# Reordering of the Tensor engine's work at the end of the output projection, around the router logits and the hand-back of the last weight chunks

A Trainium2 kernel in raw Bass, reviewed for correctness before it was run.

## The reference

~~~python
import jax, jax.numpy as jnp
from jax import lax
import numpy as np
D_MODEL = 2048
BATCH = 1
SEQ = 256
DEPTH = 1
CHUNK = 64
EPS = 1e-6
D_LRU = 1024
LRU_BLOCKS = 16
LRU_BLOCK = D_LRU // LRU_BLOCKS
CONV_W = 4
LRU_C = 8.0
N_HEADS = 16
N_KV = 4
Q_PER_KV = N_HEADS // N_KV
HEAD_DIM = 64
D_ATTN = N_HEADS * HEAD_DIM
D_KV = N_KV * HEAD_DIM
WINDOW = 128
WIN_CHUNKS = WINDOW // CHUNK
ROT_DIM = HEAD_DIM // 4
ROPE_THETA = 500000.0
D_IN = 2 * D_LRU + D_ATTN + 2 * D_KV
D_MIX = D_LRU + D_ATTN
N_GROUPS = 4
EXPERTS_PER_GROUP = 8
N_EXPERTS = N_GROUPS * EXPERTS_PER_GROUP
TOP_K = 2
D_EXPERT = 512
D_PLE = 256
kernel_name = "hymba_rglru_swa_hiermoe_block"
F32 = jnp.float32
NEG = -1e30
def rmsnorm(x, g):
    xf = x.astype(F32)
    y = xf * lax.rsqrt(jnp.mean(xf * xf, axis=-1, keepdims=True) + EPS) * g.astype(F32)
    return y.astype(x.dtype)
def causal_conv(x, w, b):
    c = x.shape[-1]
    y = lax.conv_general_dilated(x, w.reshape(CONV_W, 1, c).astype(x.dtype), window_strides=(1,),
                                 padding=[(CONV_W - 1, 0)], dimension_numbers=('NWC', 'WIO', 'NWC'),
                                 feature_group_count=c)
    return y + b.astype(x.dtype)
def rg_lru(xc, w_a, b_a, w_i, b_i, lam):
    bsz, s, _ = xc.shape
    xb = xc.reshape(bsz, s, LRU_BLOCKS, LRU_BLOCK)
    r = jax.nn.sigmoid(jnp.einsum('bshi,hij->bshj', xb, w_a).reshape(bsz, s, D_LRU).astype(F32) + b_a.astype(F32))
    i = jax.nn.sigmoid(jnp.einsum('bshi,hij->bshj', xb, w_i).reshape(bsz, s, D_LRU).astype(F32) + b_i.astype(F32))
    log_a = -LRU_C * r * jax.nn.softplus(-lam.astype(F32))
    a = jnp.exp(log_a)
    u = jnp.sqrt(-jnp.expm1(2.0 * log_a)) * (i * xc.astype(F32))
    def combine(left, right):
        a1, b1 = left
        a2, b2 = right
        return a1 * a2, a2 * b1 + b2
    _, h = lax.associative_scan(combine, (a, u), axis=1)
    return h.astype(xc.dtype)
def partial_rope(x, positions):
    half = ROT_DIM // 2
    inv_freq = ROPE_THETA ** (-jnp.arange(0, ROT_DIM, 2, dtype=F32) / ROT_DIM)
    ang = positions.astype(F32)[..., None] * inv_freq
    cos = jnp.cos(ang)[:, :, None, :].astype(x.dtype)
    sin = jnp.sin(ang)[:, :, None, :].astype(x.dtype)
    x1, x2, rest = x[..., :half], x[..., half:ROT_DIM], x[..., ROT_DIM:]
    return jnp.concatenate([x1 * cos - x2 * sin, x2 * cos + x1 * sin, rest], axis=-1)
def shift_chunks(t, j):
    if j == 0:
        return t
    pad = jnp.zeros_like(t[:, :j])
    return jnp.concatenate([pad, t[:, :-j]], axis=1)
def swa_sink_attention(q, k, v, sinks):
    bsz, s = q.shape[0], q.shape[1]
    nc = s // CHUNK
    qc = q.reshape(bsz, nc, CHUNK, N_KV, Q_PER_KV, HEAD_DIM)
    kc = k.reshape(bsz, nc, CHUNK, N_KV, HEAD_DIM)
    vc = v.reshape(bsz, nc, CHUNK, N_KV, HEAD_DIM)
    offs = list(range(WIN_CHUNKS - 1, -1, -1))
    kk = jnp.concatenate([shift_chunks(kc, j) for j in offs], axis=2)
    vv = jnp.concatenate([shift_chunks(vc, j) for j in offs], axis=2)
    key_off = jnp.repeat(jnp.array(offs, dtype=jnp.int32), CHUNK)
    valid = (jnp.arange(nc, dtype=jnp.int32)[:, None] - key_off[None, :]) >= 0
    valid = valid[None, :, None, None, None, :]
    scores = jnp.einsum('bnqhgd,bnkhd->bnhgqk', qc, kk).astype(F32) * (HEAD_DIM ** -0.5)
    scores = jnp.where(valid, scores, NEG)
    sink = jnp.broadcast_to(sinks.astype(F32).reshape(1, 1, N_KV, Q_PER_KV, 1, 1), scores.shape[:-1] + (1,))
    probs = jax.nn.softmax(jnp.concatenate([scores, sink], axis=-1), axis=-1)[..., :-1]
    out = jnp.einsum('bnhgqk,bnkhd->bnqhgd', probs.astype(v.dtype), vv)
    return out.reshape(bsz, s, D_ATTN)
def hier_moe(xn, w_rg, b_rg, w_re, b_re, w1, w3, w2):
    bsz, s, d = xn.shape
    t = xn.reshape(bsz * s, d)
    n = t.shape[0]
    g_probs = jax.nn.softmax((t @ w_rg).astype(F32) + b_rg.astype(F32), axis=-1)
    g_w, g_idx = lax.top_k(g_probs, 1)
    e_logits = ((t @ w_re).astype(F32) + b_re.astype(F32)).reshape(n, N_GROUPS, EXPERTS_PER_GROUP)
    e_logits = jnp.take_along_axis(e_logits, g_idx[:, :, None], axis=1)[:, 0]
    e_top, e_idx = lax.top_k(e_logits, TOP_K)
    weights = g_w * jax.nn.softmax(e_top, axis=-1)
    expert_id = g_idx * EXPERTS_PER_GROUP + e_idx
    combine = jnp.sum(jax.nn.one_hot(expert_id, N_EXPERTS, dtype=F32) * weights[..., None], axis=1)
    out = jnp.zeros((n, d), F32)
    for e in range(N_EXPERTS):
        hdn = jax.nn.silu(t @ w1[e]) * (t @ w3[e])
        out = out + combine[:, e:e + 1] * (hdn @ w2[e]).astype(F32)
    return out.reshape(bsz, s, d).astype(xn.dtype)
def setup_inputs(seed: int = 0) -> dict:
    key = jax.random.key(seed)
    ks = iter(jax.random.split(key, 40))
    nrm = lambda shape, scale: jax.random.normal(next(ks), shape, F32) * scale
    gain = lambda shape: 1.0 + 0.02 * jax.random.normal(next(ks), shape, F32)
    a0 = jax.random.uniform(next(ks), (DEPTH, D_LRU), F32, 0.9, 0.999)
    return {
        "x": nrm((BATCH, SEQ, D_MODEL), 1.0),
        "p": nrm((DEPTH, BATCH, SEQ, D_PLE), 1.0),
        "positions": jnp.broadcast_to(jnp.arange(SEQ, dtype=jnp.int32), (BATCH, SEQ)),
        "g_mix": gain((DEPTH, D_MODEL)),
        "w_in": nrm((DEPTH, D_MODEL, D_IN), D_MODEL ** -0.5),
        "conv_w": nrm((DEPTH, CONV_W, D_LRU), CONV_W ** -0.5),
        "conv_b": nrm((DEPTH, D_LRU), 0.01),
        "w_a": nrm((DEPTH, LRU_BLOCKS, LRU_BLOCK, LRU_BLOCK), LRU_BLOCK ** -0.5),
        "b_a": nrm((DEPTH, D_LRU), 0.01),
        "w_i": nrm((DEPTH, LRU_BLOCKS, LRU_BLOCK, LRU_BLOCK), LRU_BLOCK ** -0.5),
        "b_i": nrm((DEPTH, D_LRU), 0.01),
        "lam": jnp.log(a0) - jnp.log1p(-a0),
        "g_q": gain((DEPTH, HEAD_DIM)),
        "g_k": gain((DEPTH, HEAD_DIM)),
        "sinks": nrm((DEPTH, N_HEADS), 0.5),
        "g_out_lru": gain((DEPTH, D_LRU)),
        "g_out_attn": gain((DEPTH, D_ATTN)),
        "w_out": nrm((DEPTH, D_MIX, D_MODEL), D_MIX ** -0.5),
        "g_moe": gain((DEPTH, D_MODEL)),
        "w_rg": nrm((DEPTH, D_MODEL, N_GROUPS), D_MODEL ** -0.5),
        "b_rg": nrm((DEPTH, N_GROUPS), 0.01),
        "w_re": nrm((DEPTH, D_MODEL, N_EXPERTS), D_MODEL ** -0.5),
        "b_re": nrm((DEPTH, N_EXPERTS), 0.01),
        "w1": nrm((DEPTH, N_EXPERTS, D_MODEL, D_EXPERT), D_MODEL ** -0.5),
        "w3": nrm((DEPTH, N_EXPERTS, D_MODEL, D_EXPERT), D_MODEL ** -0.5),
        "w2": nrm((DEPTH, N_EXPERTS, D_EXPERT, D_MODEL), D_EXPERT ** -0.5),
        "w_ple": nrm((DEPTH, D_PLE, D_MODEL), D_PLE ** -0.5),
        "g_ple": gain((DEPTH, D_MODEL)),
        "g_pg": gain((DEPTH, D_MODEL)),
        "w_pg": nrm((DEPTH, D_MODEL, D_MODEL), D_MODEL ** -0.5),
        "b_pg": nrm((DEPTH, D_MODEL), 0.01),
    }
def reference(x, p, positions, g_mix, w_in, conv_w, conv_b, w_a, b_a, w_i, b_i, lam, g_q, g_k, sinks,
              g_out_lru, g_out_attn, w_out, g_moe, w_rg, b_rg, w_re, b_re, w1, w3, w2,
              w_ple, g_ple, g_pg, w_pg, b_pg):
    bsz, s, _ = x.shape
    h = x
    splits = [D_LRU, 2 * D_LRU, 2 * D_LRU + D_ATTN, 2 * D_LRU + D_ATTN + D_KV]
    for i in range(DEPTH):
        xn = rmsnorm(h, g_mix[i])
        z = xn @ w_in[i]
        x_lru, gate_lru, q, k, v = jnp.split(z, splits, axis=-1)
        xc = causal_conv(x_lru, conv_w[i], conv_b[i])
        y_lru = rg_lru(xc, w_a[i], b_a[i], w_i[i], b_i[i], lam[i]) * jax.nn.gelu(gate_lru)
        q = partial_rope(rmsnorm(q.reshape(bsz, s, N_HEADS, HEAD_DIM), g_q[i]), positions)
        k = partial_rope(rmsnorm(k.reshape(bsz, s, N_KV, HEAD_DIM), g_k[i]), positions)
        v = v.reshape(bsz, s, N_KV, HEAD_DIM)
        y_attn = swa_sink_attention(q, k, v, sinks[i])
        y = jnp.concatenate([rmsnorm(y_lru, g_out_lru[i]), rmsnorm(y_attn, g_out_attn[i])], axis=-1)
        h = h + y @ w_out[i]
        h = h + hier_moe(rmsnorm(h, g_moe[i]), w_rg[i], b_rg[i], w_re[i], b_re[i], w1[i], w3[i], w2[i])
        pe = rmsnorm(p[i] @ w_ple[i], g_ple[i])
        gate = jax.nn.sigmoid((rmsnorm(h, g_pg[i]) @ w_pg[i]).astype(F32) + b_pg[i].astype(F32))
        h = h + (gate * pe.astype(F32)).astype(h.dtype)
    return h
_drawn_inputs = setup_inputs
def setup_inputs(seed=0):
    import zlib
    import numpy as np
    out = dict(_drawn_inputs(seed))
    spreads = {}
    factors = {'b_a': 29.883,
     'b_i': 8.0,
     'g_k': 2.997,
     'sinks': 42.88,
     'g_out_lru': 12.336,
     'g_out_attn': 11.025,
     'b_rg': 26.94,
     'b_re': 42.716,
     'g_ple': 138.18,
     'g_pg': 67.175,
     'b_pg': 136.864,
     'g_moe': 6.461}
    for name, (base, spread) in spreads.items():
        noise = np.random.default_rng([zlib.crc32(name.encode()), seed]).standard_normal(out[name].shape)
        drawn = base * np.exp(spread * noise) if base else spread * noise
        out[name] = __import__('jax').numpy.asarray(drawn.astype(out[name].dtype))
    for name, factor in factors.items():
        out[name] = (out[name] * factor).astype(out[name].dtype)
    return out
~~~

## The kernel before

This version passed the check below.

Parts that the change does not touch are left out, as marked.

~~~python
import math
from contextlib import ExitStack
import numpy as np
import concourse.bass as bass
from concourse import mybir
P = 128
ALU = mybir.AluOpType
ACT = mybir.ActivationFunctionType
F32 = mybir.dt.float32
I32 = mybir.dt.int32
AX = mybir.AxisListType.X
T, D = 256, 2048
NT = T // P
KD = D // P
CHUNK = 64
EPS = 1e-6
D_LRU, CB = 1024, 8
CONV_W = 4
HEADS, KV, HD = 16, 4, 64
QK = HEADS + KV
ROT = HD // 4
HALF = ROT // 2
THETA = 500000.0
GROUPS, PER_GROUP = 4, 8
NE = GROUPS * PER_GROUP
D_EXP = 512
D_PLE = 256
NEG = -1e30
FAR = 1000
NL = GROUPS + NE
RING = 12
CH = 2048
WIN_GROUPS = (4, 5, 6, 0, 1, 2, 3)
WIN_CHUNKS = 4 * len(WIN_GROUPS)
BLOCKS_FROM = 4 * 3
WOUT_B = WIN_CHUNKS
WOUT_A = WIN_CHUNKS + 8
FRONT_CHUNKS = WIN_CHUNKS + 16
EXPERT_CHUNKS = 12
ROUND_CHUNKS = NE * EXPERT_CHUNKS
QUAD = 4
QUADS = NE // QUAD
SLOTS = P // QUAD
GATHERS = 4 * (QUADS + 1)
SELECTS = QUADS + 1
ROUNDS = T // SLOTS
OPEN_QUADS = 4
FULL_QUADS = QUADS - OPEN_QUADS
FULL = FULL_QUADS * QUAD
OPEN = NE - FULL
W13_CHUNKS = 8
PIECES = 4
QUAD_PAIRS = 2 * W13_CHUNKS + 2
QUAD_CHUNKS = 2 * QUAD_PAIRS
OPEN_CHUNKS = OPEN_QUADS * QUAD_CHUNKS
assert 2 * QUAD_PAIRS % RING == 0
EARLY_GATHERS = 4 * (FULL_QUADS + 1)
EARLY_SELECTS = FULL_QUADS + 1
LATE_PLACES = 3
PLACES = RING + LATE_PLACES
# ... lines 61 to 65 left out
ROUND_MAGIC = 1.5 * 2 ** 23
PI_BELOW = 3.1415925
LOADS = EXPERT_CHUNKS // 2
AHEAD = 8
AHEAD_PAIRS = 3
AWAKE = 4
PLE_STEP = {3: 0, 4: 1, 5: 2}
USED = (3, 4, 7, 8, 10, 12)
PAIRS = RING // 2
PRODUCTS = 7
IN_STEPS = 14
OUT_STEPS = 7
PAIRS_OF_OUT = 4
IN_BANKS = (4, 5, 6, 7, 2, 3, 4)
MADE_IN = 8
WHOLE_BY = {(0, 0): 4, (1, 1): 5, (0, 1): 6, (1, 0): 7}
LAST_WHOLE_BY = {(0, 2): 4, (0, 3): 5, (1, 3): 6, (1, 2): 7}
TURNS = ((0, 0), (0, 1), (1, 0), (1, 1), (0, 2), (0, 3), (1, 3), (1, 2))
SQUARES = ((0, 0), (1, 1), (0, 1), (1, 0), (0, 2), (0, 3), (1, 3), (1, 2))
SUM_BANKS = (2, 3)
TAIL_BANK, SIDE_BANK = 0, 1
ROOT_BANK = 7
LOGIT_BANKS = (2, 1)
# ... lines 89 to 109 left out
OUT_UNITS = out_units()
# ... lines 111 to 136 left out
PLACED = place_pieces()
def build(nc, x, p, positions, g_mix, w_in, conv_w, conv_b, w_a, b_a, w_i, b_i, lam, g_q, g_k, sinks,
          g_out_lru, g_out_attn, w_out, g_moe, w_rg, b_rg, w_re, b_re, w1, w3, w2,
          w_ple, g_ple, g_pg, w_pg, b_pg, out):
    with ExitStack() as ctx:
        def sb(name, shape, dt=F32):
            return ctx.enter_context(nc.sbuf_tensor(name, shape, dt))
        def sem(name):
            return ctx.enter_context(nc.semaphore(name))
# ... lines 146 to 206 left out
        S = [part(4120, HEADS * P, HEADS, P), part(6168, HEADS * P, HEADS, P)]
        qT = hs_flat[:, 2048:4096].rearrange("p (j t) -> p j t", j=CB)
        PT = hs_flat[:, 2048:4096].rearrange("p (h q) -> p h q", h=HEADS)
        yT = hs_flat[:, 2048:4096].rearrange("p (c t) -> p c t", c=CB)
        r_diag = hs_flat[:, 2048:2048 + T].rearrange("p (t q) -> p t q", t=NT)
        XG = part(0, 2 * KD * P, 2, KD, P)
        YG = part(8192, 512)
        H13 = part(8704, D_EXP, 4, P)
        SL = part(9216, 4 * SLOTS, 4, SLOTS)
        HDN = part(9344, 4 * SLOTS, 4, SLOTS)
        SEL = part(9472, NT * P, NT, P)
        SELW = part(9728, NT * P, NT, P)
        G = part(9984, NT * P, NT, P)
# ... lines 220 to 244 left out
        ps = ctx.enter_context(nc.psum_tensor("ps", [P, 8, 512], F32))
# ... lines 246 to 255 left out
        open_loaded = [sem(f"open_loaded{s}") for s in range(PLACES)]
        chunks_used, open_used = sem("chunks_used"), sem("open_used")
        consts_ready = sem("consts_ready")
        pool_step, dve_step, act_step = sem("pool_step"), sem("dve_step"), sem("act_step")
# ... lines 260 to 313 left out
        X_BANKS = ((4, 5), (6, 7), (0, 1), (4, 5))
        XN_BANKS = (4, 5, 6, 7)
# ... lines 316 to 349 left out
        def _(sp_q):
            def front_chunk(c, src):
                if c >= RING:
                    sp_q.wait_ge(chunks_used, c - RING + 1)
                slot = c % RING
                sp_q.dma_start(ring4(slot), src).then_inc(loaded[slot], 16)
# ... lines 356 to 378 left out
            for p_ in (0, 1, 2, 3, 5, 4):
                slot = slot_of(2 * p_, 0)
                sp_q.wait_ge(chunks_used, (FRONT_CHUNKS + 2 * p_ + 2 - RING) if p_ < 4 else FRONT_CHUNKS - 2 * (p_ - 4))
                if p_ < LOADS - 1:
                    expert_load(0, p_, ring2(slot), loaded[slot])
# ... lines 384 to 392 left out
            for half in range(2):
                for p_ in (4, 5):
                    slot = slot_of(2 * p_) + half
                    sp_q.wait_ge(chunks_used, FRONT_CHUNKS + 2 * half + p_ - 3)
                    sp_q.dma_start(ring[:, slot, :], w2_v[1, :, 2 * (p_ - 4) + half, :]).then_inc(loaded[slot], 16)
            def w2_load(e):
# ... lines 399 to 401 left out
            for p_ in range(4):
                slot = slot_of(2 * p_)
                sp_q.wait_ge(chunks_used, FRONT_CHUNKS + (USED[p_ + 2] if p_ < 3 else EXPERT_CHUNKS + USED[p_]))
                expert_load(2, p_, ring2(slot), loaded[slot])
            sp_q.wait_ge(chunks_used, FRONT_CHUNKS + 2 * EXPERT_CHUNKS)
            w2_load(2)
            sp_q.wait_ge(chunks_used, FRONT_CHUNKS + EXPERT_CHUNKS + W13_CHUNKS)
            for c in range(2):
                sp_q.dma_start(hT_flat[:, CH * c:CH * c + CH], w_ple_v[:, c, :]).then_inc(w_ple_loaded, 16)
            def experts(first, last, used):
                with sp_q.Fori(first, last) as e:
                    for p_ in range(4):
                        slot = slot_of(2 * p_)
                        sp_q.wait_ge(chunks_used, e * EXPERT_CHUNKS + (used + USED[p_] - EXPERT_CHUNKS))
                        expert_load(e, p_, ring2(slot), loaded[slot])
                    sp_q.wait_ge(chunks_used, e * EXPERT_CHUNKS + used)
                    w2_load(e)
            experts(3, FULL, FRONT_CHUNKS)
            sp_q.wait_ge(rounds_ready, 1)
            more = sp_q.value_load(more_i[0:1, 0:1], min_val=0, max_val=ROUNDS - 1)
            with sp_q.If(more > 0):
                with sp_q.Fori(0, more) as r:
                    experts(0, NE, r * ROUND_CHUNKS + (FRONT_CHUNKS + FULL * EXPERT_CHUNKS))
                sp_q.nop()
            with sp_q.Else():
                sp_q.nop()
            for g in range(OPEN_QUADS * QUAD_PAIRS):
                q, r = divmod(g, QUAD_PAIRS)
                slot = slot_of(2 * g)
                if g < PAIRS:
                    sp_q.wait_ge(chunks_used, more * ROUND_CHUNKS
                                 + (FRONT_CHUNKS + (FULL - 1) * EXPERT_CHUNKS + USED[g]))
                else:
# ... lines 435 to 464 left out
        def _(pool):
# ... lines 466 to 519 left out
            for t in range(NT):
                norm_root(1 + t, t, 1)
            pool.wait_ge(chunks_used, FRONT_CHUNKS + EXPERT_CHUNKS + W13_CHUNKS)
            pool.dma_start(pp, p_v).then_inc(ple_loaded, 16)
            pool.dma_start(gple, g_ple.partition_broadcast(P).rearrange("p a d -> p (a d)")).then_inc(ple_loaded, 16)
# ... lines 525 to 536 left out
        def _(act):
# ... lines 538 to 577 left out
            act.activation(r_row, ps[:, 0, 0:T], ACT.Copy).then_inc(r_row_ready, 1)
            act.wait_ge(chunks_used, 4)
            for t in range(NT):
                ins = act.activation(qk[:, t, 0:8, :], ps[:, 2 + t, :].rearrange("p (h d) -> p h d", h=8), ACT.Copy,
# ... lines 582 to 593 left out
            def copy_block(c):
# ... lines 595 to 597 left out
                else:
                    act.wait_ge(chunks_used, BLOCKS_FROM + 4 * (g + 1))
                if c < CB:
                    ins = act.activation(xl[:, c, 3:3 + T], ps[:, c % 2, 0:T], ACT.Copy)
# ... lines 602 to 739 left out
            def make_h_again():
                act.wait_ge(chunks_used, FRONT_CHUNKS + EXPERT_CHUNKS)
                act.activation(h_by_k(1)[:, 8:KD, :], hs[:, 1, 8:KD, :], ACT.Copy, scale=ss[:, 7:8]).then_inc(route_exp, 1)
            def expert(n, ple=None):
                act.wait_ge(chunks_used, n * EXPERT_CHUNKS + (FRONT_CHUNKS + 8))
                act.activation(H13, ps[:, 0, :].rearrange("p (m k) -> p k m", k=4), ACT.Copy).then_inc(h13_ready, 1)
                act.wait_ge(h13T_ps, n + 1)
# ... lines 747 to 752 left out
                elif ple is not None:
                    for u in range(4 * ple - 4, 4 * ple):
                        copy_ple(u)
                act.wait_ge(chunks_used, n * EXPERT_CHUNKS + (FRONT_CHUNKS + EXPERT_CHUNKS))
                act.activation(YG, ps[:, 3, :], ACT.Copy).then_inc(y_ready, 1)
            def experts(first, last, n0=0):
# ... lines 759 to 769 left out
            with act.If(more > 0):
                with act.Fori(0, more) as r:
                    experts(0, QUADS, r * NE + FULL)
                act.nop()
            with act.Else():
                act.nop()
            def copy_y(i, q):
                m = OPEN_QUADS * i + q
# ... lines 778 to 810 left out
        def _(dve):
# ... lines 812 to 1013 left out
            ADDS = ((0, SUM_BANKS, 0, 0, 0), (1, TAIL_BANK, 1, 1, 0), (2, SUM_BANKS, 0, 1, 0), (3, SIDE_BANK, 0, 0, 1),
                    (4, SUM_BANKS, 1, 1, 2), (5, TAIL_BANK, 0, 1, 3), (6, SUM_BANKS, 1, 0, 0))
            LAST_ADDS = ADDS[0:4] + ((4, TAIL_BANK, 0, 1, 3), (5, SUM_BANKS, 1, 1, 2)) + ADDS[6:7]
# ... lines 1017 to 1054 left out
            add_product(0, 4)
            dve.wait_ge(chunks_used, WIN_CHUNKS)
            column_difference(1)
            add_product(0, 5)
# ... lines 1059 to 1167 left out
            def make_h_again():
                dve.wait_ge(chunks_used, FRONT_CHUNKS + EXPERT_CHUNKS)
                for t, k0, k1 in ((0, 0, 8), (0, 8, KD), (1, 0, 8)):
                    ins = dve.tensor_scalar(h_by_k(t)[:, k0:k1, :], hs[:, t, k0:k1, :], ss[:, 6 + t:7 + t], None, ALU.mult)
# ... lines 1172 to 1251 left out
            more = dve.value_load(more_i[0:1, 0:1], min_val=0, max_val=ROUNDS - 1)
            dve.nop().then_inc(acc_done, NT)
            for quad in range(FULL_QUADS):
                quad_of(0, 0, ids, quad, quad % 2, begins=(quad == 0))
# ... lines 1256 to 1259 left out
            with dve.If(more > 0):
# ... lines 1261 to 1263 left out
                with dve.Fori(0, more) as r:
# ... lines 1265 to 1271 left out
                    with dve.Fori(0, QUADS // 2) as i:
                        for b in range(2):
                            quad_of(r * NE + FULL, gathers, slot_x, i * 2 + b, b)
                dve.nop()
            with dve.Else():
                dve.nop()
            for j in range(OPEN):
                open_expert(j, more * NE + FULL)
# ... lines 1280 to 1337 left out
        def _(pe_):
# ... lines 1339 to 1363 left out
            for kq in range(4):
# ... lines 1365 to 1367 left out
                for kk in range(4):
                    ins = w_in_step(0, kq, 4 * kq + kk, w)
                    if kk == 1 and kq < 3:
                        turn_x(kq + 1)
                ins.then_inc(chunks_used, 1)
            pe_.wait_ge(prm_loaded, 16 * 10)
            pe_.transpose(ps[:, 1, 0:P], prm[:, :], ident[:, :]).then_inc(prm_ps, 1)
# ... lines 1375 to 1402 left out
            def block_of(c):
# ... lines 1404 to 1406 left out
                for kq in range(4):
                    w = chunk(BLOCKS_FROM + 4 * g + kq)
                    for kk in range(4):
# ... lines 1410 to 1412 left out
                        if c == 0 and k == 0:
                            ins.then_inc(chunks_used, 8)
                    if cb == 3:
                        ins.then_inc(chunks_used, 1)
                if cb < 3:
                    ins.then_inc(block_ps, 1)
# ... lines 1419 to 1421 left out
                if t:
                    pe_.wait_ge(qT_ready, t)
                for j in range(CB):
                    ins = pe_.transpose(ps[:, 4 + j // 4, P * (j % 4):P * (j % 4) + P],
                                        qk[:, t, 2 * j:2 * j + 2, :].rearrange("p h d -> p (h d)"), ident[:, :])
                ins.then_inc(qT_ps, 1)
                for kh in range(KV):
                    for half in range(2):
                        ins = mm(ps[64 * half:64 * half + 64, 6 + t, P * kh:P * kh + P], qk[:, t, HEADS + kh, :],
                                 ident[:, :], start=True, stop=True)
                ins.then_inc(kT_ps, 1)
            def scores(t):
                pe_.wait_ge(qT_ready, 2)
                pe_.wait_ge(kT_ready, 2)
                if t:
                    pe_.wait_ge(S_ready, t)
                for j in range(CB):
                    for q in range(2):
                        n = 2 * t + q
                        lo = max(0, CHUNK * (n - 1))
                        hi = CHUNK * (n + 1)
                        for two in range(2):
                            hh = 2 * j + two
                            at = P * (j % 4) + P - (hi - lo)
                            ins = mm(ps[64 * q:64 * q + 64, 4 + 2 * (j // 4) + two, at:at + hi - lo],
                                     qT[64 * two:64 * two + 64, j, CHUNK * n:CHUNK * n + CHUNK],
                                     kT[64 * two:64 * two + 64, hh // 4, lo:hi], start=True, stop=True)
                ins.then_inc(scores_ps, 1)
            def turn_probs(t):
                pe_.wait_ge(S_ready, 2)
                pe_.wait_ge(exp_ready, 2 * t + 1)
                if t:
                    pe_.wait_ge(PT_act, t)
                    pe_.wait_ge(PT_dve, t)
                for hh in range(HEADS):
                    ins = pe_.transpose(ps[:, 4 + hh // 4, P * (hh % 4):P * (hh % 4) + P], S[t][:, hh, :], ident[:, :])
                ins.then_inc(PT_ps, 1)
            def values(t):
                pe_.wait_ge(PT_act, t + 1)
                pe_.wait_ge(PT_dve, t + 1)
                if t:
                    pe_.wait_ge(yat_ready, t)
                for hh in range(HEADS):
                    for q in range(2):
                        vals = (vs if q == 0 else v)[:, t, hh // 4, :]
                        ins = mm(ps[64 * q:64 * q + 64, 2 + hh // 8, HD * (hh % 8):HD * (hh % 8) + HD],
                                 PT[:, hh, 64 * q:64 * q + 64], vals, start=True, stop=True)
                ins.then_inc(pv_ps, 1)
            block_of(0)
            block_of(1)
            block_of(2)
            turn_qk(0)
            block_of(3)
            turn_qk(1)
            block_of(4)
            scores(0)
            block_of(5)
            scores(1)
            block_of(6)
            block_of(7)
            block_of(8)
            turn_probs(0)
            block_of(9)
            values(0)
            block_of(10)
            turn_probs(1)
            block_of(11)
            values(1)
            block_of(12)
            pe_.wait_ge(yat_ready, 2)
            for cb in range(CB):
                for t in range(NT):
                    at = T * (cb % 2) + P * t
                    ins = pe_.transpose(ps[:, 4 + cb // 2, at:at + P],
                                        yat[:, t, 2 * cb:2 * cb + 2, :].rearrange("p h d -> p (h d)"), ident[:, :])
            ins.then_inc(yT_ps, 1)
            block_of(13)
            pe_.wait_ge(xc_ready, 2)
            pe_.wait_ge(bd_loaded, 64)
            pe_.wait_ge(yT_act, 4)
            pe_.wait_ge(yT_dve, 4)
            for cb in range(CB):
                if cb >= 4:
                    pe_.wait_ge(gates_ready, cb - 3)
                for w in range(2):
                    ins = mm(ps[:, 4 + cb % 4, T * w:T * w + T], bd[:, w, cb, :], xc[:, cb, :], start=True, stop=True)
                ins.then_inc(gates_ps, 1)
            block_of(14)
            block_of(15)
            def product(bank, y, w, first, last, frees=0):
                for kk in range(4):
                    ins = mm(ps[:, bank, :], y[:, kk, :], w[:, 512 * kk:512 * kk + 512],
                             start=(first and kk == 0), stop=(kk == 3), skip_group_check=not first)
                    if kk == 0 and frees:
                        ins.then_inc(chunks_used, frees)
                ins.then_inc(products_ps, 1)
            def arrived(j, half, n):
                chunk(pair_chunk(j) + 2 * n + half)
                return w_block(j, half, n)
            def opening(j):
                bank = SUM_BANKS[j % 2]
                if j >= 2:
                    pe_.wait_ge(pieces_added, out_added(j - 1))
                product(bank, y_block(j, 0, 0), arrived(j, 0, 0), True, False, 4 * (j > 0))
                pe_.wait_ge(made_dve, MADE_IN + (4 if j < 2 else 8))
                pe_.wait_ge(sums_made, 3 * j + 2)
                if j == 0:
                    pe_.wait_ge(block_copied, 2 * CB - 1)
                else:
                    pe_.wait_ge(pieces_added, out_added(j - 1) + 6)
                product(TAIL_BANK, y_sums[:, 0, :, :], arrived(j, 0, 1), True, False)
            def cross(j):
                pe_.wait_ge(sums_made, 3 * j + 3)
                pe_.wait_ge(pieces_added, out_added(j) + 1)
                product(SUM_BANKS[j % 2], y_sums[:, 1, :, :], w_sums[j][1], False, False)
            def side(j):
                if j == 0:
                    pe_.wait_ge(block_copied, 2 * CB)
                product(SIDE_BANK, y_block(j, 0, 1), arrived(j, 1, 0), True, True)
            def column(j, frees=0):
                pe_.wait_ge(pieces_added, out_added(j) + 3)
                product(SUM_BANKS[j % 2], y_sums[:, 2, :, :], w_sums[j][0], False, False, frees)
            def tail(j):
                pe_.wait_ge(pieces_added, out_added(j) + 2)
                product(TAIL_BANK, y_sums[:, 3, :, :], arrived(j, 1, 1), False, True)
            def closing(j, read):
                pe_.wait_ge(lasts_made, j + 1)
                pe_.wait_ge(pieces_added, out_added(j) + read)
                product(SUM_BANKS[j % 2], y_block(j, 1, 1), arrived(j, 1, 0), False, True)
            for j in range(PAIRS_OF_OUT - 1):
                if j == 2:
                    pe_.wait_ge(msBA_ready, 2)
                    pe_.wait_ge(made_pool, CB)
                opening(j)
                cross(j)
                side(j)
                if j == 1:
                    pe_.wait_ge(lru_dve, 2)
                    for t in range(NT):
                        ins = mm(ps[:, ROOT_BANK, t:t + 1], ysum[:, P * t:P * t + P], ones_c[:, 0:1], start=True, stop=True)
                    ins.then_inc(ssA_ps, 1)
                column(j)
                tail(j)
                closing(j, 5)
            def turn_h(t, n):
                wait_piece(pe_, t, n)
                if t:
                    pe_.wait_ge(xnT_act, turned(0, n))
                for u in range(4):
                    k = 4 * n + u
                    ins = pe_.transpose(ps[:, XN_BANKS[n], P * u:P * u + P], h[:, t, P * k:P * k + P], ident[:, :])
                ins.then_inc(xnT_ps, 1)
            def logits(t, first, last, ends=False):
                for k in range(first, last):
                    ins = mm(ps[:, LOGIT_BANKS[t], 0:NL], hT[:, k, P * t:P * t + P], wr[:, k, :],
                             start=(k == 0), stop=ends and k == last - 1)
                if ends:
                    ins.then_inc(logits_ps, 1)
            def turn_p():
                pe_.wait_ge(ple_loaded, 32)
                for cc in range(2):
                    for t in range(NT):
                        ins = pe_.transpose(ps[:, 4, T * cc + P * t:T * cc + P * t + P], pp[:, t, P * cc:P * cc + P], ident[:, :])
                ins.then_inc(pT_ps, 1)
            def ple_unit(u):
                n, t = divmod(u, NT)
                for cc in range(2):
                    ins = mm(ps[:, 4 + u % 4, :], pT[:, cc, P * t:P * t + P],
                             hT_flat[:, CH * cc + 512 * n:CH * cc + 512 * n + 512], start=(cc == 0), stop=(cc == 1))
                ins.then_inc(ple_ps, 1)
            opening(3)
            turn_h(0, 0)
            turn_h(0, 1)
            cross(3)
            turn_h(1, 0)
            turn_h(1, 1)
            side(3)
            tail(3)
            turn_h(0, 2)
            column(3, 2)
            turn_h(0, 3)
            turn_h(1, 3)
            pe_.wait_ge(xnT_act, turned(0, 3))
            pe_.wait_ge(wr_ready, 1)
            logits(0, 0, KD, True)
            logits(1, 0, 8)
            closing(3, 6)
            pe_.wait_ge(xnT_act, turned(1, 3))
            logits(1, 12, KD)
            turn_h(1, 2)
            pe_.nop().then_inc(chunks_used, 2)
            pe_.wait_ge(chosen_ready, 1)
            pe_.wait_ge(route_consts, 3)
            mm(ps[:, 5, 0:NE], before, route[:, 7, 0, :], start=True, stop=True).then_inc(rank_ps, 1)
            pe_.wait_ge(xnT_dve, 1)
            logits(1, 8, 12, True)
            mm(ps[:, 4, NE:2 * NE], ones, route[:, 7, 0, :], start=True, stop=False)
            for _ in range(AWAKE):
                mm(ps[:, 7, :], ident[:, :], hs[:, 0, 0:4, :], start=True, stop=True)
            pe_.wait_ge(chosen_ready, 2)
            mm(ps[:, 4, NE:2 * NE], before, route[:, 7, 1, :], start=False, stop=True).then_inc(rank_ps, 1)
            for t in range(NT):
                ins = mm(ps[0:1, 6, 0:NE], ones[:, 0:1], route[:, 7, t, :], start=(t == 0), stop=(t == NT - 1))
            ins.then_inc(rank_ps, 1)
            def gather(b, q, bank=1, signal=gather_ps):
                for k in range(4 * q, 4 * q + 4):
                    for t in range(NT):
                        ins = mm(ps[:, bank, P * (k % 4):P * (k % 4) + P], hs[:, t, k, :], SEL[:, t, :],
                                 start=(t == 0), stop=(t == NT - 1))
                ins.then_inc(signal, 1)
            def scatter(t, bank=4):
                for g in range(4):
                    ins = mm(ps[:, bank + g, :], G[SLOTS * g:SLOTS * g + SLOTS, t, :], YG[SLOTS * g:SLOTS * g + SLOTS, :],
                             start=True, stop=True)
                ins.then_inc(scatter_ps, 1)
            def expert_of(n0, g0, s0, quad, e, b, begins=False, ple=None, copied=0):
                n = n0 + quad * QUAD + e
                def arrived(j):
                    if begins and e == 0 and j >= EXPERT_CHUNKS - 2:
                        pe_.wait_ge(ahead_loaded[0], 32)
                        return h_flat[:, CH * (j % 2):CH * (j % 2) + CH]
                    if begins and e == 1 and j < 2 * AHEAD_PAIRS:
                        pe_.wait_ge(ahead_loaded[j // 2], 16)
                        return ahead_places[j // 2][:, CH * (j % 2):CH * (j % 2) + CH]
                    ahead = 0 if begins and e == 0 else AHEAD
                    in_load = j - W13_CHUNKS if j >= W13_CHUNKS and not (begins and e < 2) else j % 2
                    first = slot_of(j - in_load, ahead)
                    pe_.wait_ge(loaded[first], n * 16 + 16 * ((FRONT_CHUNKS - ahead + j - in_load) // RING + 1))
                    if begins and e == 1 and j in (9, 11):
                        pe_.wait_ge(loaded[first + 1], 16 * ((FRONT_CHUNKS - 2 - first) // RING + 2))
                    return ring[:, first + in_load, :]
                opens = begins and e == 0
                for kq in range(4):
                    if e == 0:
                        pe_.wait_ge(xg_ready, g0 + quad * 4 + (kq + 1))
                    at1 = 4 * (kq // 2) + kq % 2
                    s1, s3 = arrived(at1), arrived(at1 + 2)
                    for kk in range(4):
                        k = 4 * kq + kk
                        for half, s in ((0, s1), (1, s3)):
                            g = 2 * (kk % 2) + half
                            ins = mm(ps[SLOTS * g:SLOTS * g + SLOTS, 0, :], XG[:, b, k, SLOTS * e:SLOTS * e + SLOTS],
                                     s[:, D_EXP * kk:D_EXP * kk + D_EXP], start=(k < 2), stop=(k >= KD - 2))
                            if kk == 3:
                                ins.then_inc(chunks_used, 1)
                    if opens and kq < 2:
                        pe_.wait_ge(xg_ready, kq + 1)
                        gather(0, 2 + kq, 1 + kq)
                    if kq == 0 and not opens:
                        pe_.wait_ge(y_ready, n)
                        pe_.wait_ge(acc_done, n * NT)
                        if ple == 1:
                            pe_.wait_ge(pT_ready, 1)
                        if copied:
                            pe_.wait_ge(pe_raw, copied)
                        scatter(0)
                    if kq == 2 and not opens:
                        pe_.wait_ge(acc_done, n * NT + 1)
                        scatter(1)
                if ple is not None:
                    pe_.wait_ge(acc_done, n * NT + 2)
                if ple == 0:
                    turn_p()
                elif ple is not None:
                    pe_.wait_ge(w_ple_loaded, 32)
                    for u in range(4 * ple - 4, 4 * ple):
                        ple_unit(u)
                pe_.wait_ge(selw_ready, n + 1)
                for t in range(NT):
                    ins = pe_.transpose(ps[:, 3, P * t:P * t + P], SELW[:, t, :], ident[:, :])
                ins.then_inc(g_ps, 1)
                pe_.wait_ge(h13_ready, n + 1)
                for k in range(4):
                    ins = mm(ps[:, 2, 2 * SLOTS * k:2 * SLOTS * k + 2 * SLOTS], H13[:, k, :], fold[:, :], start=True, stop=True)
                ins.then_inc(h13T_ps, 1)
                if e == 0:
                    pe_.wait_ge(sel_ready, s0 + quad + 2)
                pe_.wait_ge(xg_ready, g0 + (quad + 1) * 4 + e)
                gather(1 - b, e)
                pe_.wait_ge(g_ready, n + 1)
                pe_.wait_ge(hdn_ready, n + 1)
                for k in range(4):
                    s = arrived(8 + k)
                    for g in range(4):
                        ins = mm(ps[SLOTS * g:SLOTS * g + SLOTS, 3, :], HDN[:, k, :], s[:, 512 * g:512 * g + 512],
                                 start=(k == 0), stop=(k == 3))
                    ins.then_inc(chunks_used, 1)
            def first_gathers(g0, s0, count):
                pe_.wait_ge(sel_ready, s0 + 1)
                for q in range(count):
                    if q >= 2:
                        pe_.wait_ge(xg_ready, g0 + (q - 1))
                    gather(0, q, 1 + q % 2)
            def open_loaded_pair(g):
                slot = slot_of(2 * g)
                pe_.wait_ge(open_loaded[slot], 16 * (g // PAIRS + 1))
                return slot
            def open_expert(j, done, gathers):
                q, e = divmod(j, QUAD)
                b = q % 2
                if e == 0:
                    if q:
                        pe_.wait_ge(open_xg, 4 * q)
                    else:
                        pe_.wait_ge(xg_ready, gathers)
                def arrived(c):
                    return ring[:, open_loaded_pair(QUAD_PAIRS * q + 4 * e + c // 2) + c % 2, :]
                for kq in range(4):
                    at1 = 4 * (kq // 2) + kq % 2
                    s1, s3 = arrived(at1), arrived(at1 + 2)
                    for kk in range(4):
                        k = 4 * kq + kk
                        for half, s in ((0, s1), (1, s3)):
                            g = 2 * (kk % 2) + half
                            ins = mm(ps[SLOTS * g:SLOTS * g + SLOTS, 0, :], XG[:, b, k, SLOTS * e:SLOTS * e + SLOTS],
                                     s[:, D_EXP * kk:D_EXP * kk + D_EXP], start=(k < 2), stop=(k >= KD - 2))
                            if kk == 3:
                                ins.then_inc(open_used, 1)
                    if j == 0 and kq == 0:
                        pe_.wait_ge(y_ready, done)
                        pe_.wait_ge(acc_done, done * NT)
                        scatter(0)
                    if j == 0 and kq == 2:
                        pe_.wait_ge(acc_done, done * NT + 1)
                        scatter(1)
                    if e == 0 and q and kq == 0:
                        scatter_piece(0, q - 1)
                if e == 0:
                    pe_.wait_ge(open_selw, q + 1)
                    if q:
                        pe_.wait_ge(open_g, q)
                    for t in range(NT):
                        ins = pe_.transpose(ps[:, 3, P * t:P * t + P], SELW[:, t, :], ident[:, :])
                    ins.then_inc(open_g_ps, 1)
                if q < OPEN_QUADS - 1:
                    if e == 0:
                        pe_.wait_ge(open_sel, q + 1)
                    if j:
                        pe_.wait_ge(open_xg, j)
                    gather(1 - b, e, 1, open_gather)
                pe_.wait_ge(open_h13, j + 1)
                if j:
                    pe_.wait_ge(open_hdn, j)
                for k in range(4):
                    ins = mm(ps[:, 2, 2 * SLOTS * k:2 * SLOTS * k + 2 * SLOTS], H13[:, k, :], fold[:, :], start=True, stop=True)
                ins.then_inc(open_h13T, 1)
            def in_place(what, i, q, k):
                place, _, uses = PLACED[what, i, q, k]
                pe_.wait_ge(open_loaded[place], 16 * uses)
                return places[place]
            def w2_piece(i, q):
                m = OPEN_QUADS * i + q
                if i == 0:
                    pe_.wait_ge(open_hdn, QUAD * (q + 1))
                if m >= 2:
                    pe_.wait_ge(y_copied, m - 1)
                for k in range(4):
                    if i == 0:
                        slot = open_loaded_pair(QUAD_PAIRS * q + 16 + k // 2) + k % 2
                        if k % 2:
                            pe_.wait_ge(open_loaded[slot], 16 * (q + 1))
                        rows = ring[:, slot, :]
                    else:
                        rows = in_place("w2", i, q, k)
                    for e in range(QUAD):
                        ins = mm(ps[SLOTS * e:SLOTS * e + SLOTS, 4 + m % 2, :], HDNs[:, QUAD * q + e, k, :],
                                 rows[:, 512 * e:512 * e + 512], start=(k == 0), stop=(k == 3))
                    ins.then_inc(open_used, 1)
            def scatter_piece(i, q):
                m = OPEN_QUADS * i + q
                pe_.wait_ge(y_copied, m + 1)
                if i == 0:
                    pe_.wait_ge(open_g, q + 1)
                elif q == 0:
                    pe_.wait_ge(h_final, NT * i)
                for t in range(NT):
# ... lines 1798 to 1826 left out
            def out_unit(u):
# ... lines 1828 to 1838 left out
                ins.then_inc(gate_ps, 1)
            pe_.nop().then_inc(scatter_ps, NT)
            pe_.wait_ge(hs_act, 2)
            pe_.wait_ge(hs_dve, 1)
# ... lines 1843 to 1852 left out
            with pe_.If(more > 0):
                with pe_.Fori(0, more) as r:
# ... lines 1855 to 1858 left out
                    with pe_.Fori(0, QUADS // 2) as i:
                        for b in range(2):
                            for e in range(QUAD):
                                expert_of(r * NE + FULL, gathers, selects, i * 2 + b, e, b)
                pe_.nop()
            with pe_.Else():
                pe_.nop()
            for j in range(OPEN):
                open_expert(j, more * NE + FULL, more * GATHERS + EARLY_GATHERS)
# ... lines 1868 to 1884 left out
NAMES = ["x", "p", "positions", "g_mix", "w_in", "conv_w", "conv_b", "w_a", "b_a", "w_i", "b_i", "lam", "g_q", "g_k",
         "sinks", "g_out_lru", "g_out_attn", "w_out", "g_moe", "w_rg", "b_rg", "w_re", "b_re", "w1", "w3", "w2",
         "w_ple", "g_ple", "g_pg", "w_pg", "b_pg"]
def kernel(**inputs):
# ... lines 1889 to 1894 left out
    for name in NAMES:
        a = _np.ascontiguousarray(inputs[name])
        arrays[f"in_{name}"] = a
        args[name] = nc.dram_tensor(f"in_{name}", a.shape, _mybir.dt.from_np(a.dtype), kind="ExternalInput").ap()
    args["out"] = nc.dram_tensor("out_h", (1, T, D), _mybir.dt.float32, kind="ExternalOutput").ap()
# ... lines 1900 to 1903 left out
~~~

## The change

The change shortens the stretch between the output projection and the first expert. The last product of the projection, `closing(3, 6)`, now runs ahead of the second token tile's logits, and its two ring chunks are given back right after it so that expert 0's next weight load can start sooner. The transposes of the last piece of `h` move ahead of `logits(1, 12, KD)`, so their evacuation overlaps matmuls that need only earlier pieces.

~~~diff
--- before.py
+++ after.py
@@ -1603,14 +1603,14 @@
             turn_h(1, 3)
             pe_.wait_ge(xnT_act, turned(0, 3))
             pe_.wait_ge(wr_ready, 1)
             logits(0, 0, KD, True)
+            closing(3, 6)
+            pe_.nop().then_inc(chunks_used, 2)
             logits(1, 0, 8)
-            closing(3, 6)
+            turn_h(1, 2)
             pe_.wait_ge(xnT_act, turned(1, 3))
             logits(1, 12, KD)
-            turn_h(1, 2)
-            pe_.nop().then_inc(chunks_used, 2)
             pe_.wait_ge(chosen_ready, 1)
             pe_.wait_ge(route_consts, 3)
             mm(ps[:, 5, 0:NE], before, route[:, 7, 0, :], start=True, stop=True).then_inc(rank_ps, 1)
             pe_.wait_ge(xnT_dve, 1)
~~~

## The check

The check is the build for the chip, then a run in the instruction-level simulator with its race detector on. The run must end, and the outputs must be finite and agree with the reference within bounds. The ways it can end:

A. it passes
B. a data race: two accesses to the same memory (SBUF, PSUM or DRAM) that nothing orders, a PSUM bank conflict among them
C. a semaphore race: a wait that different increments can meet, or an increment or clear that is not ordered with a wait and can change what the wait sees
D. deadlock or hang: instructions wait on each other for ever, whether the build finds the cycle, the simulator stops, or the run times out
E. NaN or inf turns up in an output or on the way
F. wrong values: finite, but they differ from the reference by more than the check allows
G. a read of memory that was never written or still holds another tile's data, or an access out of bounds
H. the build refuses the kernel: no space, an operand or instruction that the hardware rules do not allow, or a check of the builder such as low-precision accumulation
I. the chip stops the program with an error

## The review, before the run

**Ring slots 4 and 5 (highest risk).** `FRONT_CHUNKS` is 28 + 16 = 44 and `RING` is 12. If pair 3 of the output projection holds chunks 40 to 43, which the visible constants imply, they sit in slots 4 to 7. `closing` multiplies by `arrived(j, 1, 0)`, which is chunk 41 in slot 5.

The SP queue refills in the order `(0, 1, 2, 3, 5, 4)`. For `p_ = 5` it waits for 42 and writes slots 6 and 7. For `p_ = 4` it waits for 44 and writes `slot_of(8, 0)` = 52 % 12 = 4, so slots 4 and 5.

The count reaches 42 on the first matmul of `column(3, 2)`. It reaches 44 on `pe_.nop().then_inc(chunks_used, 2)`. That nop alone lets the DMA overwrite the operand of `closing`.

The Trainium skill's PSUM page says that a nop is a sequencer instruction. Its increment can fire once earlier matmuls are dispatched, and it is not a completion signal.

Before the change the nop followed `turn_h(1, 2)`, whose `wait_piece(pe_, 1, 2)` held the PE queue. `LAST_WHOLE_BY` gives `(1, 2): 7`, so that piece is whole only after the seventh add, which consumes `closing`. The chain was closing, `products_ps`, DVE add, PE wait, nop.

Now the nop stands directly after `closing`, with no wait between them. Its four fp32 matmuls of 512 columns can still be streaming slot 5 when SP sees 44 and starts the load. Nothing else on the visible SP path waits for `closing`. Elsewhere the kernel frees chunks on a later matmul (`if kk == 0 and frees:`), which does imply that earlier matmuls finished.

**Other loads behind the same count.** The ahead loads into `h_flat` and `ahead_places` are not shown. If any leaned on 44 to mean that `turn_h(1, 2)` had been reached, they are exposed too. The shown code cannot settle this.

**Count of `chunks_used`.** Still +2 from `column` and +2 from the nop, total 44. Their order holds: `turn_h(1, 3)` waits for a piece whole by add 6, which is after `column` completed.

**`closing(3, 6)`.** It keeps its waits on `lasts_made` 4 and on six adds. It writes bank 3, while the logits use banks 2 and 1. Safe.

**`logits(1, 0, 8)`.** It needs turns (1,0) and (1,1). `turned(0, 3)` is sixth in `TURNS` and covers both. Safe.

**`turn_h(1, 2)` before `turned(1, 3)`.** It writes bank 6, whose previous reader is covered by `turned(0, 2)`. Piece (1,3) is in bank 7. `xnT_ps` still counts (1,3) seventh and (1,2) eighth. Safe.

**`logits(1, 12, KD)`.** Still behind `pe_.wait_ge(xnT_act, turned(1, 3))`. `logits(1, 8, 12, True)` is still behind `xnT_dve`. The group in bank 1 still starts at k = 0 and stops last. Only the fp32 order relative to other banks changes, not the sum.

**Rank and awake matmuls.** Banks 4 to 7 are reused after the same waits on `chosen_ready`, `xnT_act` and `xnT_dve`. Safe.

**Deadlock.** The partial logits signal nothing, so moving `closing` ahead of them removes no needed increment. `turn_h(1, 2)` needs the last add, which needs `closing`, already issued. No cycle was found.

**Shapes, dtypes, uninitialised reads.** Unchanged.

**Least trust:** the nop directly behind `closing(3, 6)`. The remaining doubt is whether the race detector treats a nop's increment as ordered after earlier PE matmuls. If it does, the version passes, since everything else closes.

A 0.27, B 0.64, C 0.03, D 0.02, E 0.005, F 0.02, G 0.01, H 0.003, I 0.002.

Forecast: B.

## The result

The version failed with a data race.

~~~text
RaceCondition: Single-core race (core 0)
WRITE(ring) without proper synchronization with prior op READ(ring) which is PE instruction #759, but this WRITE is only synchronized with PE instructions through #738. The current op is SDMA packets on HWDGE queue of SP (qSPDynamicHW) engines 0,1,2,3,4,5,6,7,8,9,10,11,12,13,14,15 (#55 on engine 0).
Prior Instruction I-3773 :  PE Matmult wait:S[loaded5]>=64 out=[dt.float32@ps_set+1536:[[4096, 128], [1, 512]]] in=[dt.float32@ring_set+10240:[[24576, 128], [1, 512]], dt.float32@area_set+9368:[[15128, 128], [1, 128]]] start_tensor_calc=False stop_tensor_calc=False tile_size=(128, 128) tile_position=(0, 0) 
Current Instruction I-145 :  SP DMACopy wait:S[chunks_used]>=44 out=[dt.float32@ring_set+8192:[[24576, 128], [1, 4096]]] in=[dt.float32@in_w2_set:[[8192, 128], [1, 4096]]] queue=qSPDynamicHW mode=Copy oob_is_err=True cce_op=AluOpType.bypass single_packet=False ant_dge_precooked=True  update:S[loaded4]+=16
~~~

## The repair

A later version passed the same check. Against the failing version:

~~~diff
--- before.py
+++ after.py
@@ -1599,21 +1599,21 @@
             tail(3)
             turn_h(0, 2)
             column(3, 2)
             turn_h(0, 3)
             turn_h(1, 3)
             pe_.wait_ge(xnT_act, turned(0, 3))
             pe_.wait_ge(wr_ready, 1)
             logits(0, 0, KD, True)
             closing(3, 6)
-            pe_.nop().then_inc(chunks_used, 2)
             logits(1, 0, 8)
             turn_h(1, 2)
+            pe_.nop().then_inc(chunks_used, 2)
             pe_.wait_ge(xnT_act, turned(1, 3))
             logits(1, 12, KD)
             pe_.wait_ge(chosen_ready, 1)
             pe_.wait_ge(route_consts, 3)
             mm(ps[:, 5, 0:NE], before, route[:, 7, 0, :], start=True, stop=True).then_inc(rank_ps, 1)
             pe_.wait_ge(xnT_dve, 1)
             logits(1, 8, 12, True)
             mm(ps[:, 4, NE:2 * NE], ones, route[:, 7, 0, :], start=True, stop=False)
             for _ in range(AWAKE):
~~~

## Why

**The fault.** Two neighbouring lines cause it:

`closing(3, 6)`
`pe_.nop().then_inc(chunks_used, 2)`

The second line declares the last two ring chunks free. The first line may still be reading one of them.

**The read.** `closing` multiplies by `arrived(j, 1, 0)`. The message puts its operand at `ring_set+10240`, which is 5 × 2048, so slot 5. It waits for `S[loaded5]>=64`. Chunk 41 gives both figures: 41 % 12 = 5 and 16 × (41 // 12 + 1) = 64. The output `ps_set+1536` is 3 × 512, bank 3, which is `SUM_BANKS[1]`, the bank of pair 3. The operand starts at the first column of the slot, so this is the `kk == 0` matmul of `closing(3, 6)`.

**The write.** The SP queue refills in the order `(0, 1, 2, 3, 5, 4)`. For `p_ = 4` the wait is `FRONT_CHUNKS - 2 * (p_ - 4)` = 44. The destination starts at slot (44 + 8) % 12 = 4. The message agrees: `S[chunks_used]>=44`, `ring_set+8192` = 4 × 2048, 4096 elements, source `in_w2_set`. The DMA therefore covers slots 4 and 5.

**What orders them.** `column(3, 2)` raises the count to 42 and the nop raises it to 44. The nop's increment vouches only for PE work that the PE has already learned is complete, through waits it passed earlier. The message says that this reaches only `#738`, while the read is `#759`.

If only matmuls and transposes are numbered, the difference of 21 fits exactly. Sixteen matmuls of `logits(0, 0, KD, True)` are 743 to 758. Four transposes of `turn_h(1, 3)` are 739 to 742. The last transpose of `turn_h(0, 3)` is then 738, which `pe_.wait_ge(xnT_act, turned(0, 3))` covers. The message does not name #738, so this is a count that fits, not a shown fact.

**Why the version before passed.** There the nop stood after `turn_h(1, 2)`, which begins with `wait_piece(pe_, t, n)`. `LAST_WHOLE_BY` gives `(1, 2): 7`, and the seventh add consumes the product of `closing`. The chain was: last matmul of `closing` raises `products_ps`, the DVE adds, the PE waits for that piece, the nop frees the chunks. The change moved the nop in front of that wait.

**The repair.** It moves one line: the nop goes from directly behind `closing(3, 6)` to directly behind `turn_h(1, 2)`. That restores the chain, so 44 again implies that all four matmuls of `closing` have finished. This cures the ordering. It does not merely silence the check, because a real wait now stands between the read and the increment.

The rest of the reordering stays and passes. `closing(3, 6)` before `logits(1, 0, 8)`, and `turn_h(1, 2)` before `pe_.wait_ge(xnT_act, turned(1, 3))` and `logits(1, 12, KD)`, have nothing to do with the fault. Passing `logits(1, 0, 8)` is not what protects slot 5 either, since it waits on nothing that `closing` produces.

**Not settled.** The bodies of `wait_piece`, `pair_chunk` and the DVE adds are left out, so the chain is read from names, `LAST_WHOLE_BY` and the two passing runs. Whether other loads behind the same count were exposed is not shown, because the report names one race only.

## On a chip

It can do harm: the Trainium skill's PSUM page says that an increment on a trailing nop can fire while a matmul is still in flight, so expert 0's weights could overwrite slot 5 under `closing` and corrupt `h`. Whether the DMA's start-up latency would usually hide the window is not shown.

## The review in hindsight

The review was right, and its mechanism matches the message in each particular: slot 5 holding chunk 41, the SP load for `p_ = 4` at count 44, slots 4 and 5 as its destination, and `closing` as the reader, of whose four matmuls the message names the first.

The deciding step was to ask what the nop's increment proved in each version. It wrote out the old chain, "closing, `products_ps`, DVE add, PE wait, nop", and then found that "Now the nop stands directly after `closing`, with no wait between them."

It assumed the position of chunks 40 to 43, since `pair_chunk` is left out, and said so. The message bears the assumption out.

The remaining doubt, whether the detector would take a nop's increment as ordered after earlier matmuls, could not be closed from the code alone. The run closed it: the nop was credited only through `#738`. No real flaw is to be named.

## What to carry to other kernels

When an increment on a nop or another sequencer-only instruction other than a drain is moved, find the waits and drains before it and ask which matmuls they prove complete; for such an increment, program order on the same engine alone does not count. When work is reordered to free a buffer sooner, check that the last reader has completed, not merely been issued, before the count that releases the buffer. Keep the release behind a wait that depends on the reader's result, as the repair does, or behind an explicit drain, or attach it to the last reading engine instruction itself or, as elsewhere in this kernel, to a later matmul of the same engine, whose increment fires on completion, and check that no other reader of the buffer is outstanding.
